# A change to a kernel

A Trainium2 kernel in raw Bass. Each change is traced through the code before it is run; then its result is given, and at the end why.

## The inputs

From the reference program:

~~~python
D_MODEL = 1024
BATCH = 1
SEQ = 512
DEPTH = 1
DEC_BATCH = 8
DEC_SEQ = 1
PAST_LEN = 4096
PAGE_SIZE = 128
D_MIX = D_MODEL
D_SSM = D_MIX // 2
D_GMLP = D_MIX - D_SSM
SSM_GROUP = 16
N_SSM_GROUPS = D_SSM // SSM_GROUP
SSM_STATE = 64
CHUNK = 128
N_GMLP_HEADS = 4
GMLP_HEAD = D_GMLP // N_GMLP_HEADS
N_EXPERT_GROUPS = 4
EXPERTS_PER_GROUP = 8
N_EXPERTS = N_EXPERT_GROUPS * EXPERTS_PER_GROUP
TOP_K_INNER = 2
D_EXPERT = D_MODEL // 2
D_IN = 2 * D_SSM + 2 * D_GMLP
EPS = 1e-6
DT_MIN = 1e-3
DT_MAX = 1e-1
kernel_name = 'hymba_s5_gmlp_hmoe_step'
~~~

The reference program's inputs, by name, type and shape:

~~~text
x_prompt: float32 [1, 512, 1024]
x_sample: float32 [8, 1, 1024]
state_ssm_re: float32 [1, 8, 32, 64]
state_ssm_im: float32 [1, 8, 32, 64]
norm1_g: float32 [1, 1024]
w_in: float32 [1, 1024, 2048]
lam_re: float32 [1, 32, 64]
lam_im: float32 [1, 32, 64]
log_dt: float32 [1, 32]
ssm_b_re: float32 [1, 32, 64, 16]
ssm_b_im: float32 [1, 32, 64, 16]
ssm_c_re: float32 [1, 32, 16, 64]
ssm_c_im: float32 [1, 32, 16, 64]
ssm_d: float32 [1, 32, 16]
gmlp_norm_g: float32 [1, 4, 128]
gmlp_w_s: float32 [1, 4, 128, 128]
gmlp_b_s: float32 [1, 4, 128]
out_norm_ssm_g: float32 [1, 512]
out_norm_gmlp_g: float32 [1, 512]
w_out: float32 [1, 1024, 1024]
norm2_g: float32 [1, 1024]
w_router_group: float32 [1, 1024, 4]
b_router_group: float32 [1, 4]
w_router_expert: float32 [1, 1024, 32]
b_router_expert: float32 [1, 32]
w_gate: float32 [1, 32, 1024, 512]
w_up: float32 [1, 32, 1024, 512]
w_down: float32 [1, 32, 512, 1024]
final_norm_g: float32 [1024]
~~~

## The kernel

This version passes the check below. Parts that the changes do not touch are left out, as marked.

~~~python
import itertools
import math
from contextlib import ExitStack
import concourse.bass as bass
from concourse import mybir
D = 1024
DS = 512
NP_, NS = 512, 8
NTOK = NP_ + NS
NT = 5
ROWS = [128, 128, 128, 128, NS]
KD = D // 128
NQ, NST = 16, 128
T = 4
NB = NP_ // T
# ... lines 16 to 21 left out
DE = 512
C = 64
NX = 2 * NTOK // C
NSLOT, UNIT = 10, 4096
# ... lines 26 to 29 left out
ROW = DE + 4
# ... lines 31 to 37 left out
def build(nc, a, o):
    f32, i32, bf16 = mybir.dt.float32, mybir.dt.int32, mybir.dt.bfloat16
    ALU, ACT, AX = mybir.AluOpType, mybir.ActivationFunctionType, mybir.AxisListType
    ctx = ExitStack()
    with ctx:
# ... lines 43 to 46 left out
        x2_d = nc.dram_tensor("x2_d", (2 * NTOK, ROW), f32, kind="Internal").ap()
        y2_d = nc.dram_tensor("y2_d", (2 * NTOK, D), f32, kind="Internal").ap()
        mem = sb("mem", [128, ARENA + 24928])
# ... lines 50 to 64 left out
        def view(at, *shape):
            return at_word(ARENA + at, *shape)
        QT = at_word(0, NQ, 2, 160)
        MT = at_word(5120, NQ, 128)
        U = at_word(7168, NQ, UC)
# ... lines 70 to 105 left out
        sigT = cut(0, 4, NTOK)
# ... lines 107 to 120 left out
        squared = [cut(0, D), cut(2048, D)]
        x2 = view(12288, NT, D)
        gfb = view(18432, D)
        xg = view(19456, 2, ROW)
        xgT = view(21504, 2, KD, C)
        hT = view(22528, 2, 4, C)
        yst = cut(0, 2, DE)
        y_kept = cut(1024, D)
        gated = cut(2048, 2, DE)
        sg, hh = gated, gated
        yin = ring[:, 6:9, :].rearrange("p s (c n) -> p (s c) n", n=D)
        ident = sb("ident", [128, 128])
        tiny = sb("tiny", [128, 96])
        ss = tiny[:, 34:66].rearrange("p (a n) -> p a n", a=4)
        fx = tiny[:, 66:71]
        epsc = tiny[:, 71:72]
        halfpi = tiny[:, 72:73]
        half_ss, half_mean, second = (tiny[:, 74 + k:75 + k] for k in range(3))
        row_base = tiny[:, 77:78]
        root_of = tiny[:, 78:80]
        g2 = tiny[:, 84:92]
        st = sb("st", [128, 64])
        def early(at, *shape):
            return view(22368 + at, *shape)
        def small(at, *shape):
            return view(23808 + at, *shape)
# ... lines 147 to 158 left out
        isc = small(102, 2).bitcast(i32)
        igx = small(104, 2).bitcast(i32)
        cw = small(106, 2, NT)
# ... lines 162 to 172 left out
        xxg = view(17408, ROW)
        xyst = xxg[:, 0:DE]
        xhT = view(23040, 4, C)
        xxgT = view(23296, KD, C)
        xsg = view(23296, DE)
        xhh = xsg
        xprod = view(17408, 2 * NT, NE)
        xtile = view(17728, 3, 2 * NT)
        xoh = as_bf16(view(17760, NT * (NX + 1))).rearrange("p (k x) -> p k x", k=2 * NT)
        xentry = as_bf16(view(17856, 2 * NT * (NX + 1))).rearrange("p (k x w) -> p k x w", k=2 * NT, w=2)
        xrow = view(18048, 4, NE)
# ... lines 184 to 186 left out
        ids = view(18176, 4, 2 * NE)
        ohb = sb("ohb", [128, NT, 32], bf16)
        trib = sb("trib", [128, 128], bf16)
        oneb = sb("oneb", [128, 128], bf16)
        iof = iot[:, 0:NE]
# ... lines 192 to 203 stand in the diff
        x_in = [sem(f"x_in{u}") for u in range(2)]
        w_full = [sem(f"w_full{s}") for s in range(NSLOT)]
        pk_in, b_in, mid_in = map(sem, "pk_in b_in mid_in".split())
        st_out = sem("st_out")
# ... lines 208 to 224 left out
        n2sq, n2rt, rest_in, x2T_ps, x2T_ev, lg_ps, lg_ev, wr_rdy, rt_rdy = map(
            sem, "n2sq n2rt rest_in x2T_ps x2T_ev lg_ps lg_ev wr_rdy rt_rdy".split())
# ... lines 227 to 237 left out
        y_in = [sem(f"y_in{t}") for t in range(NT)]
        x2_out, root_out, zero_out, tokens_rdy, cw3_rdy, cw_ps, picks_rdy, rest_out, y_last = map(
            sem, "x2_out root_out zero_out tokens_rdy cw3_rdy cw_ps picks_rdy rest_out y_last".split())
        f_acc, f_ps, f_sum, f_sq, f_rt, f_done, f_out = map(sem, "f_acc f_ps f_sum f_sq f_rt f_done f_out".split())
        block = ctx.enter_context(nc.Block())
# ... lines 243 to 251 stand in the diff
        for e in range(1, NE - 2):
            UNITS += [(e, 0), (e, 1), (e - 1, 2)]
        UNITS += [(NE - 3, 2)] + [(e, j) for e in range(NE - 2, NE) for j in range(3)]
        def place_of(e, j):
            q = UNITS.index((e, j))
            before = PRIOR.get(q % NSLOT, 0) + (len(PIECES.get(q % NSLOT, (0,))) - 1 if q >= NSLOT else 0)
            return q % NSLOT, (q // NSLOT + 1 + before) * 16
# ... lines 259 to 269 left out
        def u_copy(ql, e, half):
            ps = (psA, psB)[half]
            src = ps[32 * ql:32 * ql + 32, :, 0:256].rearrange("p (m h) (b j) -> p j m h b", h=2, j=T)[:, 3 - e]
            dst = U[32 * e:32 * e + 32, :, NS:NS + NB].rearrange("p (x l) (h b) -> p l x h b", l=4, h=2)[:, ql, 2 * half:2 * half + 2]
            return dst, src
        U_SAMPLE = {3: 0, 0: NS + NB}
        def u_sample(ql, e, half):
            at, ps = U_SAMPLE[e], (psA, psB)[half]
            src = ps[32 * ql:32 * ql + 32, :, 256:256 + NS].rearrange("p (m h) n -> p h m n", h=2)[:, 1]
            dst = U[32 * e:32 * e + 32, :, at:at + NS].rearrange("p (x l) n -> p l x n", l=4)[:, ql, 2 * half:2 * half + 2]
            return dst, src
# ... lines 281 to 286 stand in the diff
        @block.sync
        def _(sp):
            def unit(s, src):
# ... lines 290 to 293 left out
            for t in range(NT):
                sp.dma_start(x2[0:ROWS[t], t, :], xsrc(t)).then_inc(x_in[t // 3], 16)
# ... lines 296 to 309 left out
            sp.dma_start(y2_d[0:1024, :].rearrange("(a p) n -> p a n", p=128), zeros.unsqueeze(1).to_broadcast([128, 8, D])).then_inc(zero_out, 16)
            sp.dma_start(y2_d[1024:2 * NTOK, :], zeros[0:2 * NTOK - 1024]).then_inc(zero_out, 16)
            sp.wait_ge(ub_ps, 4)
            unit(7, (ring[:, 7, :], a["w_out"][0]))
            def load(q):
                e, j = UNITS[q]
                s = q % NSLOT
                unit(s, (ring[:, s, :], w_dn[e] if j == 2 else w_gu[2 * e + j]))
            def load_blocks(q, k0, k1):
                e, j = UNITS[q]
                s = q % NSLOT
                words = slice(2 * DE * k0, 2 * DE * k1)
                unit(s, (ring[:, s, words], (w_dn[e] if j == 2 else w_gu[2 * e + j])[:, words]))
            def reuse_tile(n):
                sp.wait_ge(x2_out, 16 * max(n + 1, 2))
# ... lines 325 to 327 left out
            def store_x2(n):
                t = ORDER[n]
                sp.wait_ge(o_ev, n + 1)
                sp.dma_start(x2_rows(t)[:, :, 0:DE], x2[0:ROWS[t], t, :].rearrange("p (h n) -> p h n", h=2)).then_inc(x2_out, 16)
            sp.wait_ge(s_ev, NH)
            sp.dma_start(g2, a["norm2_g"]).then_inc(rest_in, 16)
            sp.dma_start(brb[:, 0:NG], a["b_router_group"].to_broadcast([128, NG])).then_inc(rest_in, 16)
            sp.dma_start(brb[:, NG:], a["b_router_expert"].to_broadcast([128, NE])).then_inc(rest_in, 16)
            sp.wait_ge(mixb_rdy, 4)
            sp.dma_start(wr, a["w_router"]).then_inc(rest_in, 16)
# ... lines 338 to 353 left out
            sp.dma_start(x2_rows(3)[:, 0, 0:DE], x2[:, 3, 0:DE]).then_inc(x2_out, 16)
# ... lines 355 to 357 left out
            sp.dma_start(x2_rows(3)[:, 1, 0:DE], x2[:, 3, DE:D]).then_inc(x2_out, 16)
# ... lines 359 to 361 left out
            sp.wait_ge(x2_out, 16 * (NT + 1))
            sp.wait_ge(xg_in[0], 16)
            load_blocks(9, 3, 4)
            def load_piece(q, n):
                e, j = UNITS[q]
                s = q % NSLOT
# ... lines 368 to 371 left out
            load_piece(NSLOT, 0)
            sp.wait_ge(gu_part, 2)
            load_piece(NSLOT, 1)
            sp.wait_ge(gu_half, 1)
            load_piece(NSLOT, 2)
            sp.wait_ge(gu_part, 3)
            load_piece(NSLOT + 1, 0)
            sp.wait_ge(gu_ps, 1)
            load_piece(NSLOT + 1, 1)
            for q in range(NSLOT + 2, 3 * NE):
                e_old, j_old = UNITS[q - NSLOT]
                if j_old == 0:
                    sp.wait_ge(gu_half, e_old + 1)
                elif j_old == 1:
                    sp.wait_ge(gu_ps, e_old + 1)
# ... lines 387 to 413 stand in the diff
            steps = [0]
            def link(ins):
                steps[0] += 1
                ins.then_inc(act_step, 1)
                act.wait_ge(act_step, steps[0])
# ... lines 419 to 424 left out
            def scale_x(k):
                act.wait_ge(in_k[IN_GROUP[k]], 32 * IN_GROUP.count(IN_GROUP[k]))
                A(xTg[:, k, :], xTg[:, k, :], ACT.Copy, scale=g1[:, k:k + 1]).then_inc(xg_rdy, 1)
# ... lines 428 to 434 left out
            A(sc[:, 3, :], sc[:, 0, :], ACT.Exp, scale=4.0)
            A(pw[:, 3], pw[:, 1], ACT.Sin, scale=TWO_PI_IN)
            A(pw[:, 4], pw[:, 1], ACT.Sin, scale=PI_IN).then_inc(trig_rdy, 1)
            for k in range(2, KD):
                scale_x(k)
            for t in range(NT):
                act.wait_ge(x_in[t // 3], X_ROWS[t // 3] * 16)
                ins = A(junk[t][0:ROWS[t]], x2[0:ROWS[t], t, :], ACT.Square, accum_out=st[0:ROWS[t], t:t + 1])
            link(ins)
            A(st[:, 8:13], st[:, 0:5], ACT.Sqrt, scale=1.0 / D, bias=epsc[:, :]).then_inc(rms_rdy, 1)
            act.wait_ge(diag_rdy, 1)
            for t in range(4):
                act.wait_ge(vb_ps, t + 1)
                A(vb[:, t, :], psA[:, t, :], ACT.Gelu, scale=st[:, 16 + t:17 + t]).then_inc(vb_ev, 1)
# ... lines 449 to 453 left out
            def squares(t):
                v = vb[:, t, :] if t < 4 else vbs[0:NS]
                for h in range(NH):
                    A(vsq[:, t, 128 * h:128 * h + 128] if t < 4 else vsq_s[h][0:NS], v[:, 128 * h:128 * h + 128], ACT.Square,
                      accum_out=st[0:ROWS[t], 24 + 4 * t + h:25 + 4 * t + h])
# ... lines 459 to 462 left out
            link(A(vbs[0:NS], vbs[0:NS], ACT.Gelu, scale=st[0:NS, 20:21]))
            squares(4)
            link(A(st[0:1, 63:64], st[0:1, 63:64], ACT.Copy))
            A(st[:, 24:44], st[:, 24:44], ACT.Sqrt, scale=1.0 / 128, bias=epsc[:, :]).then_inc(gr, 1)
# ... lines 467 to 477 left out
            A(r0, r0, ACT.Sin, scale=TWO_PI_IN)
            A(r1, r1, ACT.Sin, scale=-TWO_PI_IN, bias=halfpi[:, :]).then_inc(rot_rdy, 1)
# ... lines 480 to 488 left out
            def decay(w):
                if w:
                    act.wait_ge(dec_used, w)
                A(dec[:, :, 1:NB], sc[:, 3, 4 * w:4 * w + 4].unsqueeze(2).to_broadcast([128, 4, NB - 1]), ACT.Copy).then_inc(dec_rdy, 1)
# ... lines 493 to 508 left out
            def square_b(m):
                act.wait_ge(yb_rdy, m + 1)
                A(sT[:, m, :], uT[:, m, :], ACT.Square).then_inc(sqb_rdy, 1)
# ... lines 512 to 523 left out
            def root_of_sums(ready):
                A(rrow.rearrange("p (a n) -> p a n", a=2), psA[:, 0:2, 0:HALF], ACT.Sqrt, scale=1.0 / DS, bias=epsc[:, :]).then_inc(ready, 1)
# ... lines 526 to 531 left out
            for m in range(4):
                act.wait_ge(ya_rdy, m + 1)
                A(sigT[:, m, :], mixA[:, m, :], ACT.Square).then_inc(sqa_rdy, 1)
# ... lines 535 to 537 left out
            def square(n, t):
                r = ROWS[t]
                act.wait_ge(o_ev, n + 1)
                A(squared[n % 2][0:r], x2[0:r, t, :], ACT.Square, accum_out=ss[0:r, 0, t:t + 1]).then_inc(n2sq, 1)
                act.wait_ge(n2sq, n + 1)
                A(ss[0:r, 1, t:t + 1], ss[0:r, 0, t:t + 1], ACT.Sqrt, scale=1.0 / D, bias=epsc[0:r, :]).then_inc(n2rt, 1)
            def store_root(n, t):
                r = ROWS[t]
                act.wait_ge(rt_rdy, n + 1 if n < NT - 1 else NT + 1)
                act.dma_start(x2_rows(t)[:, :, DE:ROW], x2_root[0:r, t:t + 1, :].to_broadcast([r, 2, 4])).then_inc(root_out, 16)
            def x2T_copy(n, t):
                act.wait_ge(x2T_ps, n + 1)
                r = ROWS[t]
# ... lines 551 to 567 left out
            A(squared[0][:, 0:512], x2[:, 3, 0:512], ACT.Square, accum_out=half_ss).then_inc(n2sq, 1)
# ... lines 569 to 571 left out
            A(squared[0][:, 512:1024], x2[:, 3, 512:1024], ACT.Square, accum_out=ss[:, 0, 3:4]).then_inc(n2sq, 1)
            act.wait_ge(n2sq, NT + 1)
            act.wait_ge(rt_rdy, NT)
            A(ss[:, 1, 3:4], ss[:, 0, 3:4], ACT.Sqrt, scale=1.0 / D, bias=half_mean).then_inc(n2rt, 1)
            act.wait_ge(ex_in, 1)
            A(ex[:, :, :], ex[:, :, :], ACT.Exp).then_inc(ex_out, 1)
            A(fx[:, 0:1], epsc[:, :], ACT.Silu)
            act.wait_ge(xtbl_rdy, 1)
            def further(x0, x1, other):
                with act.If(x0 < x1), act.Fori(x0, x1) as x:
                    act.wait_ge(xx_gu, x + 1)
                    A(xsg[64:128], other[0:64, 1, :], ACT.Silu, scale=xxg[0:64, DE:DE + 1]).then_inc(xx_sg, 1)
# ... lines 584 to 587 left out
            def tile_step(s, i, u, before=True):
# ... lines 589 to 593 left out
                A(sg[64:128, u, :], ps[0:64, 1, :], ACT.Silu, scale=root_of[0:64, u:u + 1]).then_inc(sg_rdy, 1)
# ... lines 595 to 614 left out
            A(sg[64:128, 0, :], psA[0:64, 1, :], ACT.Silu, scale=root_of[0:64, 0:1]).then_inc(sg_rdy, 1)
# ... lines 616 to 619 left out
            A(sg[64:128, 1, :], psB[0:64, 1, :], ACT.Silu, scale=root_of[0:64, 1:2]).then_inc(sg_rdy, 1)
            A(fx[:, 0:1], epsc[:, :], ACT.Sqrt)
            act.wait_ge(hT_ps, NE)
            A(hT[:, 1, :, :], psB[:, 2, 0:256].rearrange("p (k c) -> p k c", k=4), ACT.Copy).then_inc(hT_ev, 1)
            act.wait_ge(dn_ps, NE - 1)
            for h in range(2):
                A(y_kept[0:C, 512 * h:512 * h + 512], psA[64 * h:64 * h + 64, 3, :], ACT.Copy).then_inc(y_last, 1)
            act.wait_ge(dn_ps, NE)
# ... lines 628 to 644 stand in the diff
            steps = [0]
            def link(ins):
                steps[0] += 1
                ins.then_inc(dve_step, 1)
                dve.wait_ge(dve_step, steps[0])
            def tt(out, x, y, op):
                return V.tensor_tensor(out, x, y, op)
            def ts(out, x, s1, s2, op1, op2=None):
                return V.tensor_scalar(out, x, s1, s2, op1) if op2 is None else V.tensor_scalar(out, x, s1, s2, op1, op2)
            V.memset(epsc[:, :], EPS)
            V.memset(halfpi[:, :], math.pi / 2)
            link(V.memset(st[:, :], 1.0))
            V.memset(ss[:, :, :], 1.0).then_inc(ms_rdy, 1)
# ... lines 658 to 660 left out
            e5 = idx[:, 0:5].unsqueeze(1).to_broadcast([128, NQ, 5])
            by5 = lambda v: v.unsqueeze(2).to_broadcast([128, NQ, 5])
# ... lines 663 to 681 left out
            link(V.reciprocal(c[12], c[8]))
# ... lines 683 to 705 left out
            k_r = c[14].unsqueeze(2).to_broadcast([128, NQ, 16])
            k_i = c[15].unsqueeze(2).to_broadcast([128, NQ, 16])
            cmul(Bc[:, 0], Bc[:, 1], k_r, k_i, Bb[:, 0], Bb[:, 1], prod1[:, :, 0, :], prod1[:, :, 1, :])
            Lb = lambda r: Lp[:, r, :, 0:T].unsqueeze(3).to_broadcast([128, NQ, T, 16])
            Bx = lambda r: Bc[:, r].unsqueeze(2).to_broadcast([128, NQ, T, 16])
            def input_map(r):
                link(tt(prod1, Lb(0), Bx(r), ALU.mult))
                link(tt(prod2, Lb(1), Bx(1 - r), ALU.mult))
                for g in range(2):
                    h = slice(64 * g, 64 * g + 64)
# ... lines 716 to 721 left out
            link(V.reciprocal(st[:, 16:21], st[:, 8:13]))
            tt(diag[0:NS, 4, 0:NS], ident[0:NS, 0:NS], st[0:NS, 20:21].to_broadcast([NS, NS]), ALU.mult)
            tt(diag[:, 0:4, :], ident[:, :].unsqueeze(1).to_broadcast([128, 4, 128]),
               st[:, 16:20].unsqueeze(2).to_broadcast([128, 4, 128]), ALU.mult).then_inc(diag_rdy, 1)
            dve.wait_ge(xg_rdy, KD)
            dve.wait_ge(rs_ps, 1)
            tt(hnT[:, :, NP_:NTOK], xTg[:, :, NP_:NTOK], psB[:, 1, 0:NS].unsqueeze(1).to_broadcast([128, KD, NS]),
               ALU.mult).then_inc(hn_rdy, 1)
            for k in range(KD):
                tt(hnT[:, k, 0:NP_], xTg[:, k, 0:NP_], psB[:, 0, :], ALU.mult).then_inc(hn_rdy, 1)
            b4 = c[10].unsqueeze(2).to_broadcast([128, NQ, NB])
            bx = idx.unsqueeze(1).to_broadcast([128, NQ, NB])
# ... lines 734 to 825 left out
            for h in range(NH):
                dve.wait_ge(s_ps, NH)
                tt(sT[:, h, 0:NP_].rearrange("p (c i) -> p c i", c=4), psB[:, h, :].rearrange("p (c i) -> p c i", c=4),
                   bsb[:, h, :].unsqueeze(1).to_broadcast([128, 4, 128]), ALU.add).then_inc(s_ev, 1)
# ... lines 830 to 865 left out
            dve.wait_ge(rest_in, 16 * 4)
# ... lines 867 to 884 left out
            def root(n, t):
                r = ROWS[t]
                dve.wait_ge(n2rt, n + 1)
                V.reciprocal(x2_root[0:r, t, :], ss[0:r, 1, t:t + 1].to_broadcast([r, 4])).then_inc(rt_rdy, 1)
# ... lines 889 to 922 left out
            def place(n, t):
# ... lines 924 to 928 left out
                tt(row_oh[0:r, t], rank_at[0:r].unsqueeze(1).to_broadcast([r, 2, C]),
                   Wp[0:r, t, :].unsqueeze(2).to_broadcast([r, 2, C]), ALU.is_equal).then_inc(slot_rdy, 1)
            for n, t in enumerate(ORDER[0:4]):
                if t < 4:
                    dve.wait_ge(o_ps, n + 1)
                    dve.wait_ge(x_in[t // 3], X_ROWS[t // 3] * 16)
                    x2t = x2[:, t, :].rearrange("p (h n) -> p h n", h=2)
# ... lines 936 to 961 left out
            V.tensor_scalar(half_mean, half_ss, 1.0 / D, EPS, ALU.mult, ALU.add).then_inc(rt_rdy, 1)
# ... lines 963 to 977 left out
            tt(ex[:, :, 0:NG], LG[:, :, 0:NG], R(0).unsqueeze(2).to_broadcast([128, NT, NG]), ALU.subtract)
# ... lines 979 to 990 left out
            link(tt(over, W(Wp).unsqueeze(2).to_broadcast([128, 2 * NT, 8]), thr.unsqueeze(1).to_broadcast([128, 2 * NT, 8]), ALU.is_ge))
            link(V.tensor_reduce(W(Wq), over, AX.X, ALU.add))
            V.tensor_scalar(W(Wm), W(Wq), 0.5, None, ALU.is_lt)
            link(V.scalar_tensor_tensor(W(Wr), W(Wq), float(-C), W(Wp), ALU.mult, ALU.add))
            tt(row_oh.rearrange("p t j c -> p (t j) c"), rank_at.unsqueeze(1).to_broadcast([128, 2 * NT, C]),
               W(Wr).unsqueeze(2).to_broadcast([128, 2 * NT, C]), ALU.is_equal)
            link(tt(xprod, oh12.rearrange("p t j e -> p (t j) e"), d.unsqueeze(1).to_broadcast([128, 2 * NT, NE]), ALU.mult))
            first, tile = xtile[:, 0, :], xtile[:, 1, :]
            link(V.tensor_reduce(first, xprod, AX.X, ALU.add))
# ... lines 1000 to 1002 left out
            link(tt(xoh, iot[:, 0:NX + 1].unsqueeze(1).to_broadcast([128, 2 * NT, NX + 1]),
                    tile.unsqueeze(2).to_broadcast([128, 2 * NT, NX + 1]), ALU.is_equal))
            tt(xentry, xoh.unsqueeze(3).to_broadcast([128, 2 * NT, NX + 1, 2]),
               vals.rearrange("p t j w -> p (t j) w").unsqueeze(2).to_broadcast([128, 2 * NT, NX + 1, 2]), ALU.mult).then_inc(xslot_rdy, 1)
            def gated_by(out, silu, up, root):
                return V.scalar_tensor_tensor(out, up, root, silu, ALU.mult, ALU.mult)
            def turned_rows(out, ps):
                by_half = lambda v: v.rearrange("p (h j) c -> p h j c", h=2)
                return tt(by_half(out), ps.rearrange("p (j h c) -> p h j c", h=2, c=C),
                          by_half(g2.unsqueeze(2).to_broadcast([128, KD, C])), ALU.mult)
# ... lines 1013 to 1045 left out
            link(V.tensor_reduce(R(1), ex[:, :, 0:NG], AX.X, ALU.add))
            link(V.reciprocal(R(2), R(1)))
            link(V.tensor_scalar(R(3), ex[:, :, NG], 1.0, None, ALU.add))
            link(V.reciprocal(R(3), R(3)))
            link(tt(cw[:, 0, :], R(3), R(2), ALU.mult))
            link(tt(cw[:, 1, :], cw[:, 0, :], ex[:, :, NG], ALU.mult))
            left, part = of_last[:, 0], of_last[:, 1]
            by_e = lambda v: v.unsqueeze(3).to_broadcast([128, NT, 2, 2])
            link(tt(left, oh12[:, :, :, NE - 2:NE], by_e(Wm), ALU.mult))
            link(tt(left, left, by_e(cw.rearrange("p j t -> p t j")), ALU.mult))
# ... lines 1056 to 1061 left out
            tile_step(0, 0, early=True)
            dve.wait_ge(zero_out, 32)
            dve.wait_ge(tokens_rdy, 1)
            dve.wait_ge(cw_ps, 1)
# ... lines 1066 to 1074 stand in the diff
                tile_step(i * 2 + 1, 1)
                tile_step(i * 2 + 2, 0)
            tile_step(NE - 3, 1)
            xT_copy(NE - 1, 1)
# ... lines 1079 to 1081 left out
            further(x0, x1, psA, psB, turned=True)
            dve.wait_ge(sg_rdy, NE - 1)
            gated_by(hh[0:64, 0, :], sg[64:128, 0, :], psA[64:128, 1, :], root_of[64:128, 0:1]).then_inc(h_done, 1)
            further(x1, x2_, psB, psA)
# ... lines 1086 to 1121 stand in the diff
            steps = [0]
            def link(ins):
                steps[0] += 1
                ins.then_inc(pool_step, 1)
                pool.wait_ge(pool_step, steps[0])
            def tt(out, x, y, op):
                return G.tensor_tensor(out, x, y, op)
            link(G.memset(ident[:, :], 0.0))
            link(G.affine_select(out=ident[:, :], in_=ident[:, :], compare_op=ALU.not_equal, fill=1.0, base=0,
                                 pattern=[[-1, 128]], channel_multiplier=1))
            G.iota(idx, [[1, NB]], base=0, channel_multiplier=0, allow_small_or_imprecise_dtypes=True).then_inc(consts, 1)
            G.memset(ones_m, 1.0)
            G.memset(dec, 0.0)
            G.memset(QT, 0.0).then_inc(consts, 1)
            pool.wait_ge(ang_rdy, 1)
            G.memset(MT, 0.0)
            G.memset(U[:, :, 0:NS], 0.0)
            G.memset(U[:, :, NS + NB:UC], 0.0).then_inc(consts, 1)
            pool.wait_ge(mid_in, 64)
            G.affine_select(out=WT, in_=WT, compare_op=ALU.is_ge, fill=0.0, base=0,
                            pattern=[[0, NH], [1, 128]], channel_multiplier=-1).then_inc(ws_masked, 1)
            link(G.memset(trib[:, :], 1.0))
            G.memset(oneb[:, :], 1.0)
            G.affine_select(out=trib[:, :], in_=trib[:, :], compare_op=ALU.is_gt, fill=0.0, base=0,
                            pattern=[[1, 128]], channel_multiplier=-1)
            G.iota(iot, [[1, C]], base=0, channel_multiplier=0, allow_small_or_imprecise_dtypes=True).then_inc(iota_rdy, 1)
            pool.wait_ge(ptst_rdy, 1)
            pool.wait_ge(pk_in, 16)
            L1 = [Lp[:, i, :, 1].unsqueeze(1).to_broadcast([128, NS, NQ]) for i in range(2)]
# ... lines 1151 to 1157 left out
            G.memset(H[:, :, :, NS:NS + 1], 0.0).then_inc(h0_rdy, 1)
            pool.wait_ge(s_ev, NH)
            G.memset(zeros, 0.0).then_inc(consts, 1)
            pool.wait_ge(st_out, 16 * 5)
            pool.wait_ge(rta_rdy, 1)
            at = rank_at.rearrange("p (g k i) -> p g k i", g=2, k=16)
            G.iota(at[:, :, :, 0], [[32, 2], [1, 16]], base=0, channel_multiplier=0, allow_small_or_imprecise_dtypes=True)
            G.iota(at[:, :, :, 1], [[32, 2], [-1, 16]], base=31, channel_multiplier=0, allow_small_or_imprecise_dtypes=True)
            for j in range(2):
                ins = G.iota(rowid[:, :, j], [[128, NT]], base=j * NTOK - EMPTY, channel_multiplier=1,
                             allow_small_or_imprecise_dtypes=True)
            ins.then_inc(vals_rdy, 1)
            pool.wait_ge(x2_out, 16 * (NT + 1))
            pool.wait_ge(root_out, 16 * NT)
            pool.wait_ge(tbl_rdy, 1)
            def gather(dst, rows_ap):
                return G.indirect_dma_start(out=dst, out_offset=None, in_=x2_d[:, :],
                                            in_offset=bass.IndirectOffsetOnAxis(ap=rows_ap, axis=0),
                                            bounds_check=2 * NTOK - 1, oob_is_err=False)
            def scatter(src, rows_ap):
                return G.indirect_dma_start(out=y2_d.rearrange("t (h n) -> (t h) n", h=2),
                                            out_offset=bass.IndirectOffsetOnAxis(ap=rows_ap, axis=0),
                                            in_=src, in_offset=None, bounds_check=4 * NTOK - 1, oob_is_err=False)
            def wait_before(signal, count):
                count = count if isinstance(count, int) else pool.to_reg(count)
                pool.wait_ge(tbl_rdy, 1)
                pool.wait_ge(signal, count)
            def fetch_first(s):
                gather(xg[:, s, :], tbl[:, s, 0:1]).then_inc(xg_in[s], 16)
            def fetch(s, u):
                G.tensor_copy(ig[:, u:u + 1], tbl[:, bass.ds(s, 1), 0]).then_inc(ig_rdy, 1)
                wait_before(ig_rdy, s - 1)
                gather(xg[:, u, :], ig[:, u:u + 1]).then_inc(xg_in[u], 16)
            def store(s, n_stored, u):
                stored(pool, n_stored, u)
                G.tensor_copy(isc[:, u:u + 1], tbl[:, bass.ds(s, 1), 1]).then_inc(is_rdy, 1)
                wait_before(y_cp, s + 1)
                pool.wait_ge(is_rdy, s + 1)
                scatter(yst[:, u, :], isc[:, u:u + 1]).then_inc(y_out[u], 16)
            def fetch_further(x):
# ... lines 1198 to 1200 left out
                G.tensor_copy(igx[:, :], tblx[:, bass.ds(x, 1), :].rearrange("c t w -> c (t w)")).then_inc(xx_ig, 1)
# ... lines 1202 to 1221 left out
            G.iota(tokens, [[2, NTOK]], base=0, channel_multiplier=0, allow_small_or_imprecise_dtypes=True).then_inc(tokens_rdy, 1)
            pool.wait_ge(zero_out, 32)
            pool.wait_ge(tokens_rdy, 1)
            pool.wait_ge(xtbl_rdy, 1)
            x_first = pool.value_load(xb[0:1, 1:2], min_val=0, max_val=NX)
# ... lines 1227 to 1232 stand in the diff
                tile_step(i * 2 + 1, i, 1)
                tile_step(i * 2 + 2, i, 0)
            tile_step(NE - 3, NE // 2 - 2, 1)
            store(NE - 3, NE // 2 - 2, 1)
            x0, x1, x2_ = (pool.value_load(xb[0:1, NE - 2 + k:NE - 1 + k], min_val=0, max_val=NX) for k in range(3))
            further(x0, x1)
# ... lines 1239 to 1244 stand in the diff
        @block.tensor
        def _(pe):
            def mm(out, lhsT, rhs, start, stop):
                return nc.tensor.matmul(out, lhsT, rhs, start=start, stop=stop, skip_group_check=True)
            def tr(out, in_):
                p = in_.shape[0]
                b0 = in_.base_partition() if callable(in_.base_partition) else in_.base_partition
                return nc.tensor.transpose(out, in_, ident[b0:b0 + p, b0:b0 + p])
            def keep_busy(n, out=psB[:, 1, 0:128]):
                for k in range(n):
                    mm(out, ident[:, :], ident[:, :], True, True)
            pe.wait_ge(consts, 1)
            keep_busy(9)
            for k in range(KD):
                pe.wait_ge(xg_rdy, k + 1)
                if k == 7:
                    pe.wait_ge(consts, 2)
                    pe.wait_ge(diag_rdy, 1)
                    for t in range(4):
                        mm(psB[:, 0, 128 * t:128 * t + 128], ones_m, diag[:, t, :], True, True)
                    mm(psB[:, 1, 0:NS], ones_m[0:NS], diag[0:NS, 4, 0:NS], True, True).then_inc(rs_ps, 1)
                for t in range(4):
                    ins = mm(psA[:, t, :], xTg[:, k, 128 * t:128 * t + 128], as8(6)[:, k, :], k == 0, k == KD - 1)
                    if k == KD - 1:
                        ins.then_inc(vb_ps, 1)
            for k in range(KD):
                j = k % 4
                ins = mm(psB[32 * j:32 * j + NS, 2, :], xTg[:, k, NP_:NTOK], as8(6)[:, k, :], k < 4, k >= 4)
            ins.then_inc(vbp_ps, 1)
            def to_T(ps, b, w, m, halves, first=None):
                for k in range(KD):
                    if first:
                        pe.wait_ge(first, k + 2)
                    for j, (lo, hi) in enumerate(halves):
                        ins = mm(ps[:, b + j, 0:hi - lo], w[:, k, 128 * m:128 * m + 128], hnT[:, k, lo:hi], k == 0, k == KD - 1)
                return ins
            BLOCKS, EVEN = ((0, 256), (256, NTOK)), ((0, HALF), (HALF, NTOK))
# ... lines 1282 to 1300 left out
            for x in range(4):
                for r in range(3):
                    for j in range(4):
                        q = 4 * x + j
                        out = psA[32 * j:32 * j + 32, 3, 128 * x:128 * x + 128]
                        if r < 2:
                            ins = mm(out, PTst[:, q, r, 0, :], QT[:, q, r, 0:128], r == 0, False)
                        else:
                            ins = mm(out[:, 0:32], Dd[0:32, q, :], ident[0:32, 0:32], False, True)
            ins.then_inc(m_ps, 1)
            def v_wave(w):
                if w:
                    pe.wait_ge(v_used, w)
                for r in range(2):
                    for j in range(4):
                        ins = mm(by_pair(psB)[:, 4 * r + j, 0:YC], PT[:, 4 * w + j, r, :], U[:, 4 * w + j, NS:UC], True, True)
# ... lines 1317 to 1333 left out
            for h in range(NH):
                for t in range(4):
                    ins = mm(psB[:, h, 128 * t:128 * t + 128], vb[:, t, 128 * h:128 * h + 128], WT[:, h, :], True, True)
# ... lines 1337 to 1410 left out
            def count_before(n, t):
# ... lines 1412 to 1417 left out
                mm(out, trib[0:r, 0:r], ohb[0:r, t, :], n == 0, True).then_inc(pre_ps, 1)
# ... lines 1419 to 1485 left out
            def gate_up(out, xT, e, half=None, halfway=None):
                for k in range(KD):
                    if k == 4 and halfway:
                        halfway()
                    unit, count = place_of(e, k // 4)
                    if k % 4 == 0:
                        pe.wait_ge(w_full[unit], count)
# ... lines 1493 to 1504 left out
            def down(out, hT_, e):
                unit, count = place_of(e, 2)
                pe.wait_ge(w_full[unit], count)
# ... lines 1508 to 1511 left out
            def wait_before(signal, count):
                count = count if isinstance(count, int) else pe.to_reg(count)
                pe.wait_ge(slot_rdy, 1)
                pe.wait_ge(signal, count)
# ... lines 1516 to 1570 left out
            def last_weights():
                pe.wait_ge(cw3_rdy, 1)
                for n, (t, j) in enumerate(itertools.product(range(NT), range(2))):
                    r = ROWS[t]
                    ins = mm(psB[0:C, 3, 0:8], row_oh[0:r, t, j, :], cw3[0:r, t, j].rearrange("p e w -> p (e w)"), n == 0, n == 2 * NT - 1)
                ins.then_inc(cw_ps, 1)
            x0, x1 = tile_step(1, x0, x1, halfway=last_weights)
            pe.wait_ge(picks_rdy, 1)
# ... lines 1579 to 1599 left out
            pe.wait_ge(hT_ev, NE - 1)
            down(psA[:, 3, :], hT[:, 0], NE - 2).then_inc(dn_ps, 1)
            pe.wait_ge(h_done, NE)
# ... lines 1603 to 1627 stand in the diff
def kernel(**inputs):
    import numpy as np
    import concourse.bacc as bacc
    from concourse.bass_utils import run_bass_kernel_spmd
# ... lines 1632 to 1636 left out
    halves = [by_row(given[n][0], KD).reshape(NE, 2, 4, 128, DE) for n in ("w_gate", "w_up")]
    given["w_gu"] = np.stack(halves, 2).transpose(0, 1, 4, 3, 2, 5).reshape(2 * NE, 128, UNIT)
# ... lines 1639 to 1643 left out
    given["x_T"] = x_all.T.reshape(KD, 128, NTOK)
    w_in = by_row(given["w_in"][0], KD)
    for j, n in enumerate(("w_xa", "w_ga", "w_ub")):
        given[n] = w_in[:, :, DS * j:DS * j + DS].transpose(1, 0, 2).reshape(128, UNIT)
    given["w_vb"] = w_in[:, :, 3 * DS:]
    given["w_out"] = given["w_out"][0].reshape(2, 4, 128, D).transpose(0, 2, 1, 3).reshape(2, 128, UNIT)
# ... lines 1650 to 1668 left out
    outs = [nc.dram_tensor(f"out_{i}", s, mybir.dt.float32, kind="ExternalOutput").ap() for i, s in enumerate(_OUTS)]
# ... lines 1670 to 1675 left out
~~~

## The check

Each version is built for the chip and then run in the instruction-level simulator with its race detector on. The run must end, and the outputs must be finite and agree with the reference within bounds. A version can fail by a data race, a semaphore race, a deadlock, NaN or inf, wrong values, a read of memory that it has not written, or a refusal by the build. The simulator fills memory that was never written with NaN and refuses most reads of bytes that still belong to an earlier tile. The race detector takes semaphore waits and drains, with what follows from them, as order. Queue order serves between TensorE's matmuls and transposes, except in the row-tile case below; on another engine it does not order a compute instruction's write after an earlier compute instruction's read, whatever the distance. It also counts as data races, when nothing orders them, two engines on one PSUM bank and 32-partition quadrant, reads included; two matmuls from different row tiles of one tiling mode into one bank and quadrant; and two Pool instructions in which different Q7 cores both read or both write the same 16 partitions, the cores being counted from each operand's start partition. A wait on an engine's compute instruction covers its earlier compute instructions. Most reads of SBUF or PSUM bytes last written under another tensor's name are refused, padding included.

## Change 1, to the kernel above

~~~diff
--- before.py
+++ after.py
@@ -192,12 +192,16 @@
         xb = sb("xb", [1, NE + 1], i32)
         zeros = at_word(46656, D)
         ylast = y_kept[64:128]
-        picks = view(20488, NTOK)
+        picks = view(20488, NP_ + 32)
         tokens = cut(1024, NTOK)[64:128]
         x2_root = tiny[:, 0:20].rearrange("p (t w) -> p t w", w=4)
         of_last = small(1016, 2, NT, 2, 2)
         cw3 = as_bf16(small(1056, NT * 2 * 4)).rearrange("p (t j e w) -> p t j e w", t=NT, j=2, e=2)
         tok_cw = tiny[64:128, 92:96]
+        WQ = D // 4
+        xq, yq0, yq1, gfq = (view(16384 + WQ * k, WQ) for k in range(4))
+        cwq, sumq, rootq, scaleq = tiny[:, 20:22], tiny[:, 22:23], tiny[:, 23:24], tiny[:, 24:25]
+        same_row = st[:, 0:32]
         psA = ctx.enter_context(nc.psum_tensor("psA", [128, 4, 512], f32))
         psB = ctx.enter_context(nc.psum_tensor("psB", [128, 4, 512], f32))
         in_k = [sem(f"in_k{k}") for k in range(KD // 2)]
@@ -243,9 +247,9 @@
         w_gu = a["w_gu"]
         w_dn = a["w_down"]
         ORDER = (0, 4, 1, 2, 3)
-        LAST_ORDER = (0, 1, 4, 2, 3)
-        LAST_PS = [psA[:, 0:2, :], psA[:, 2:4, :], psB[:, 0:2, :], psA[:, 0:2, :], psB[0:NS, 2:4, :]]
-        IN_PSUM = (0, 1)
+        LAST_PS = [psA[:, 0:2, :], psA[:, 2:4, :], psB[:, 0:2, :], psA[:, 0:2, :], psB[:, 2, 0:D // 4]]
+        ROW_SUMS = psB[:, 3, 0:1]
+        IN_PSUM = (0, 3)
         PRIOR = {6: 2, 7: 3 + 1, 9: 3}
         PIECES = {0: ((0, 1), (1, 2), (2, 4)), 1: ((0, 2), (2, 4))}
         UNITS = [(0, 0), (0, 1)]
@@ -281,6 +285,8 @@
         own = {0: psA[:, 2:4, :], 1: psB[:, 0:2, :], 2: psB[:, 2:4, :], 3: psA[:, 2:4, :], 4: psA[:, 0:2, :]}
         def x2_rows(t):
             return x2_d[256 * t:256 * t + 2 * ROWS[t], :].rearrange("(p h) n -> p h n", h=2)
+        def halves(v):
+            return v.rearrange("p (a n) -> p a n", a=2)
         def stored(eng, n, u):
             if not isinstance(n, int) or n > 0:
                 eng.wait_ge(y_out[u], n * 16)
@@ -387,27 +393,36 @@
                 else:
                     sp.wait_ge(dn_ps, e_old + 1)
                 load(q)
+                if q == 2 * NSLOT:
+                    sp.wait_ge(tokens_rdy, 2)
+                    for k in range(4):
+                        at = slice(32 * k, 32 * k + NS)
+                        sp.dma_start(gfq[at], a["final_norm_g"][WQ * k:WQ * k + WQ].unsqueeze(0).to_broadcast([NS, WQ])).then_inc(rest_in, 16)
+                        sp.dma_start(xq[at], x2_d[2 * NP_:2 * NTOK, WQ * (k % 2):WQ * (k % 2) + WQ].rearrange("(r h) n -> r h n", h=2)[:, k // 2]).then_inc(y_in[4], 16)
             sp.dma_start(gfb, a["final_norm_g"].unsqueeze(0).to_broadcast([128, D])).then_inc(rest_in, 16)
             sp.wait_ge(gu_ps, NE - 2)
             sp.wait_ge(dn_ps, NE - 2)
+            sp.wait_ge(rest_out, 1)
             def residual(t):
                 sp.dma_start(x2[0:ROWS[t], t, :].rearrange("p (h n) -> p h n", h=2), x2_rows(t)[:, :, 0:DE]).then_inc(y_in[t], 16)
-            for t in LAST_ORDER[0:3]:
+            for t in range(2):
                 residual(t)
-            sp.wait_ge(rest_out, 1)
+            sp.wait_ge(rest_out, 2)
             for u in range(2):
                 sp.wait_ge(y_out[u], 16 * (NE // 2 - 1))
-            for n, t in enumerate(LAST_ORDER):
-                if n >= 3:
+            for t in range(4):
+                if t >= 2:
                     residual(t)
                 for c in range(2):
                     r0 = c * NTOK + t * 128
                     sp.dma_start(yin[0:ROWS[t], 2 * t + c, :], y2_d[r0:r0 + ROWS[t], :]).then_inc(y_in[t], 16)
-            for n, t in enumerate(LAST_ORDER):
-                sp.wait_ge(f_done, n + 1)
-                dst = o[0][0, t * 128:(t + 1) * 128, :] if t < 4 else o[1].rearrange("b l d -> (b l) d")
-                sp.dma_start(dst, x2[0:ROWS[t], t, :]).then_inc(f_out, 16)
-            sp.wait_ge(f_out, 16 * NT)
+            for q in range(4):
+                for c in range(2):
+                    sp.dma_start((yq0, yq1)[c][32 * q:32 * q + NS], y2_d[c * NTOK + NP_:c * NTOK + NTOK, WQ * q:WQ * q + WQ]).then_inc(y_in[4], 16)
+            for t in range(4):
+                sp.wait_ge(f_done, t + 1 if t < 3 else NT)
+                sp.dma_start(o[0][0, t * 128:(t + 1) * 128, :], x2[:, t, :]).then_inc(f_out, 16)
+            sp.wait_ge(f_out, 16 * 8)
         @block.scalar
         def _(act):
             A = nc.scalar.activation
@@ -628,17 +643,24 @@
             act.wait_ge(picks_rdy, 1)
             for h in range(2):
                 A(ylast[:, 512 * h:512 * h + 512], psB[64 * h:64 * h + 64, 3, :], ACT.Copy).then_inc(y_last, 1)
-            for n, t in enumerate(LAST_ORDER):
-                r = ROWS[t]
-                if t in IN_PSUM:
-                    act.wait_ge(f_ps, n + 1)
-                    total = LAST_PS[t]
-                else:
-                    act.wait_ge(f_sum, n + 1 - len(IN_PSUM))
-                    total = x2[0:r, t, :].rearrange("p (a n) -> p a n", a=2)
-                A(yin[0:r, 2 * t, :].rearrange("p (a n) -> p a n", a=2), total, ACT.Square, accum_out=fx[0:r, t:t + 1]).then_inc(f_sq, 1)
-                act.wait_ge(f_sq, n + 1)
-                A(ss[0:r, 2, t:t + 1], fx[0:r, t:t + 1], ACT.Sqrt, scale=1.0 / D, bias=epsc[0:r, :]).then_inc(f_rt, 1)
+            def root_of_sum(t, total):
+                A(halves(yin[:, 2 * t, :]), total, ACT.Square, accum_out=fx[:, t:t + 1]).then_inc(f_sq, 1)
+                act.wait_ge(f_sq, t + 1 if t == 0 else t + 2)
+                A(ss[:, 2, t:t + 1], fx[:, t:t + 1], ACT.Sqrt, scale=1.0 / D, bias=epsc[:, :]).then_inc(f_rt, 1)
+            act.wait_ge(f_ps, 1)
+            root_of_sum(0, LAST_PS[0])
+            act.wait_ge(f_sum, 1)
+            A(yq0, xq, ACT.Square, accum_out=sumq).then_inc(f_sq, 1)
+            for t in (1, 2):
+                act.wait_ge(f_sum, t + 1)
+                root_of_sum(t, halves(x2[:, t, :]))
+            act.wait_ge(f_ps, 5)
+            A(rootq, ROW_SUMS, ACT.Sqrt, scale=1.0 / D, bias=epsc[:, :]).then_inc(f_rt, 1)
+            act.wait_ge(f_ps, 6)
+            root_of_sum(3, LAST_PS[3])
+            act.wait_ge(f_done, 4)
+            for q in range(4):
+                act.dma_start(o[1].rearrange("b l d -> (b l) d")[:, WQ * q:WQ * q + WQ], xq[32 * q:32 * q + NS]).then_inc(f_out, 16)
         @block.vector
         def _(dve):
             V = nc.vector
@@ -1066,9 +1088,14 @@
             V.tensor_copy(tok_cw[:, 0:2], tbl[0:C, NE - 2:NE, 0])
             link(V.tensor_reduce(tok_cw[:, 2:4], psB[0:C, 3, 0:8].rearrange("c (e w) -> c e w", e=2)[:, :, 0:3], AX.X, ALU.add))
             def picks_of(k):
-                return V.tensor_scalar(picks[64 * k:64 * k + 64], tokens, tok_cw[:, k:k + 1], tok_cw[:, 2 + k:3 + k], ALU.is_equal, ALU.mult)
+                return V.tensor_scalar(picks[64 * k:64 * k + 64, 0:NTOK], tokens, tok_cw[:, k:k + 1], tok_cw[:, 2 + k:3 + k], ALU.is_equal, ALU.mult)
             picks_of(0)
             picks_of(1).then_inc(picks_rdy, 1)
+            dve.wait_ge(tokens_rdy, 2)
+            V.tensor_reduce(same_row, ident[:, :].rearrange("p (q r) -> p r q", q=4), AX.X, ALU.add)
+            for q in range(4):
+                ins = V.tensor_copy(cwq[32 * q:32 * q + NS], cw[0:NS, :, 4])
+            ins.then_inc(picks_rdy, 1)
             tile_step(1, 1)
             tile_step(2, 0)
             with dve.Fori(1, NE // 2 - 2) as i:
@@ -1086,36 +1113,39 @@
             dve.wait_ge(sg_rdy, NE)
             gated_by(hh[0:64, 1, :], sg[64:128, 1, :], psB[64:128, 1, :], root_of[64:128, 1:2]).then_inc(h_done, 1)
             def add_rows(t):
-                r = ROWS[t]
-                dve.wait_ge(y_in[t], 48)
+                dve.wait_ge(y_in[t], 48 if t < 4 else 64 + 128)
+                acc, rows, by = ((x2[:, t, :], yin[:, 2 * t:2 * t + 2, :], cw[:, :, t]) if t < 4
+                                 else (xq, view(16384 + WQ, 2, WQ), cwq))
                 for j in range(2):
-                    ins = V.scalar_tensor_tensor(x2[0:r, t, :], yin[0:r, 2 * t + j, :], cw[0:r, j, t:t + 1], x2[0:r, t, :],
-                                                 ALU.mult, ALU.add)
+                    ins = V.scalar_tensor_tensor(acc, rows[:, j], by[:, j:j + 1], acc, ALU.mult, ALU.add)
                     if j == 0:
                         link(ins)
                 ins.then_inc(f_acc, 1)
-            for t in LAST_ORDER:
+            for t in range(4):
                 add_rows(t)
-            def add_kept(n, t):
-                dve.wait_ge(f_ps, n + 1)
-                dve.wait_ge(f_acc, n + 1)
-                x2t = x2[0:ROWS[t], t, :].rearrange("p (a n) -> p a n", a=2)
-                tt(x2t, x2t, LAST_PS[t], ALU.add).then_inc(f_sum, 1)
-            def scaled(n, t):
-                r = ROWS[t]
-                total = LAST_PS[t] if t in IN_PSUM else x2[0:r, t, :].rearrange("p (a n) -> p a n", a=2)
-                dve.wait_ge(f_rt, n + 1)
-                link(V.reciprocal(ss[0:r, 3, t:t + 1], ss[0:r, 2, t:t + 1]))
-                V.scalar_tensor_tensor(x2[0:r, t, :].rearrange("p (a n) -> p a n", a=2), total, ss[0:r, 3, t:t + 1],
-                                       gfb[0:r].rearrange("p (a n) -> p a n", a=2), ALU.mult, ALU.mult).then_inc(f_done, 1)
-            dve.wait_ge(rest_in, 16 * 5)
-            for n in range(2):
-                scaled(n, n)
-            add_kept(2, LAST_ORDER[2])
-            for n in range(3, NT):
-                add_kept(n, LAST_ORDER[n])
-                scaled(n - 1, LAST_ORDER[n - 1])
-            scaled(NT - 1, LAST_ORDER[NT - 1])
+            def add_kept(t, count):
+                dve.wait_ge(f_ps, count)
+                dve.wait_ge(f_acc, t + 1)
+                total = halves(x2[:, t, :]) if t < 4 else xq
+                tt(total, total, LAST_PS[t], ALU.add).then_inc(f_sum, 1)
+            def scaled(t, count):
+                dve.wait_ge(f_rt, count)
+                link(V.reciprocal(ss[:, 3, t:t + 1], ss[:, 2, t:t + 1]))
+                V.scalar_tensor_tensor(halves(x2[:, t, :]), LAST_PS[t] if t in IN_PSUM else halves(x2[:, t, :]), ss[:, 3, t:t + 1],
+                                       halves(gfb), ALU.mult, ALU.mult).then_inc(f_done, 1)
+            dve.wait_ge(rest_in, 16 * 9)
+            scaled(0, 1)
+            dve.wait_ge(picks_rdy, 2)
+            add_rows(4)
+            add_kept(4, 2)
+            add_kept(1, 3)
+            add_kept(2, 4)
+            scaled(1, 2)
+            scaled(2, 3)
+            dve.wait_ge(f_rt, 4)
+            link(V.reciprocal(scaleq, rootq))
+            V.scalar_tensor_tensor(xq, xq, scaleq, gfq, ALU.mult, ALU.mult).then_inc(f_done, 1)
+            scaled(3, 5)
         @block.gpsimd
         def _(pool):
             G = nc.gpsimd
@@ -1227,6 +1257,10 @@
             with pool.If(x_first > 0):
                 fetch_further(0)
             tile_step(0, 0, 0, before=False)
+            pool.wait_ge(x2_out, 16 * (NT + 1))
+            G.memset(view(16384, 4 * WQ), 0.0)
+            G.memset(picks[:, NTOK:NP_ + 32], 0.0)
+            G.memset(cwq, 0.0).then_inc(tokens_rdy, 1)
             tile_step(1, 0, 1)
             tile_step(2, 0, 0)
             with pool.Fori(1, NE // 2 - 2) as i:
@@ -1239,6 +1273,7 @@
             with pool.If(x1 < x2_):
                 fetch_further(x1)
             further(x1, x2_)
+            G.memset(isc[:, 0:1], 0).then_inc(rest_out, 1)
             with pool.If(x2_ > 0):
                 wait_before(xx_out, x2_ * 16)
             G.memset(igx[:, 0:1], 0).then_inc(rest_out, 1)
@@ -1603,25 +1638,33 @@
             h_T(psB[:, 2, :], hh[0:64, 1, :]).then_inc(hT_ps, 1)
             pe.wait_ge(hT_ev, NE)
             down(psB[:, 3, :], hT[:, 1], NE - 1).then_inc(dn_ps, 1)
+            def kept(t, halves=(0, 1)):
+                for h in halves:
+                    if t == 0:
+                        pe.wait_ge(y_last, 3 + h)
+                    ins = mm(LAST_PS[t][:, h, :], picks[:, 128 * t:128 * t + 128], y_kept[:, 512 * h:512 * h + 512], t not in IN_PSUM, True)
+                ins.then_inc(f_ps, 1)
+            pe.wait_ge(tokens_rdy, 2)
+            pe.wait_ge(picks_rdy, 2)
             def rest(t):
                 pe.wait_ge(f_acc, t + 1)
                 for h in range(2):
                     mm(LAST_PS[t][:, h, :], ident[:, :], x2[:, t, 512 * h:512 * h + 512], True, False)
-            def kept(n, t):
-                for h in range(2):
-                    if n == 0:
-                        pe.wait_ge(y_last, 3 + h)
-                    ins = mm(LAST_PS[t][:, h, :], picks[:, 128 * t:128 * t + ROWS[t]], y_kept[:, 512 * h:512 * h + 512], t not in IN_PSUM, True)
-                ins.then_inc(f_ps, 1)
             rest(0)
             pe.wait_ge(y_last, 2)
-            kept(0, 0)
-            rest(1)
-            kept(1, 1)
-            kept(2, LAST_ORDER[2])
-            kept(3, LAST_ORDER[3])
+            kept(0)
+            for q in range(4):
+                ins = mm(LAST_PS[4][32 * q:32 * q + 32], picks[:, NP_:NP_ + 32], y_kept[:, WQ * q:WQ * q + WQ], True, True)
+            ins.then_inc(f_ps, 1)
+            kept(1)
+            kept(2)
             pe.wait_ge(f_done, 1)
-            kept(4, LAST_ORDER[4])
+            rest(3)
+            pe.wait_ge(f_sq, 2)
+            for q in range(4):
+                ins = mm(ROW_SUMS[32 * q:32 * q + 32], same_row, sumq, True, True)
+            ins.then_inc(f_ps, 1)
+            kept(3)
 _NAMES = ['x_prompt', 'x_sample', 'x_T', 'w_xa', 'w_ga', 'w_ub', 'w_vb', 'pack', 'b_T', 'c_T', 'ws_T', 'gmlp_norm_g',
           'gmlp_b_s', 'w_out', 'norm2_g', 'w_router', 'b_router_group', 'b_router_expert', 'w_gu', 'w_down', 'final_norm_g']
 _OUTS = [(1, NP_, D), (NS, 1, D), (128, NQ), (128, NQ), (128, NS, NQ), (128, NS, NQ), (1, NS, 1, DS)]
~~~

### Trace

1. Inventory, in diff order.
 - Names: `picks` grows to 544 words. Four 256-word views sit at 16384. `cwq`, `sumq`, `rootq` and `scaleq` sit in `tiny[:, 20:25]`, and `same_row` is `st[:, 0:32]`.
 - Orders: `LAST_PS[4]` becomes psB bank 2, `ROW_SUMS` is psB bank 3, and `IN_PSUM` is (0, 3).
 - A helper `halves` is added.
 - SP: eight DMAs at q = 20, split `rest_out` waits, eight sample `y` DMAs, new output loop.
 - ACT: new order of squares and roots, four output DMAs.
 - DVE: `same_row`, `cwq`, a new tail.
 - Pool: three memsets raising `tokens_rdy`, and a memset of `isc[:, 0:1]` raising `rest_out`.
 - PE: quartered sample sum, row-sum matmuls, new order.

2. Space. `x2 = view(12288, NT, D)` ends at 17408, so `view(16384, 4 * WQ)` is exactly tile 4 of `x2`. `xxg` starts at 17408. `xg` ends at 19456 + 1032 = 20488, and `picks` covers 20488 to 21032, below `xgT` at 21504. `tiny[:, 20:25]` lies between `x2_root` (0:20) and `ss` (34:66). Left-out lines could name other views there; no printed one overlaps.

3. Is tile 4 of `x2` free when Pool clears it? Pool waits `x2_out` 96, and it has already waited `root_out` 80 and `tbl_rdy`. The stores, the squares and the routing of tile 4 precede those. SP writes `xq` and `gfq` only after `tokens_rdy` 2, so those loads follow the clear.

4. DMA layout. `x2_d[1024:1040, ...]` split as (r h) gives [8, 2, 256], and index `k // 2` selects the half. For k = 3 that is half 1, columns 256:512, which is features 768:1024. `y_in[4]` gets 4 + 8 DMAs, 192 = `64 + 128`. `rest_in` gets 4 + 4 + 1, hence 16 * 9. The DVE wait for 64 lies ahead of the routing that the q = 20 loads depend on.

5. Can the new `tokens_rdy` 2 waits hang? Pool raises it after `tile_step(0, 0, 0, before=False)`. DVE waits after its own tile 0 step, and SP after load 20. The inner lines of Pool's step are left out; its visible parts `fetch` and `value_load` need only earlier signals. No printed cycle appears.

6. Unused rows of each quadrant. The memsets zero `xq`, `yq0`, `yq1`, `gfq` and `cwq`, and picks columns 520:544. Rows 8 to 31 therefore carry 0, and the root becomes sqrt(EPS), which is finite. DVE writes `cwq[32q:32q+8]` after `tokens_rdy` 2, and reads it after `picks_rdy` 2. Those copies have one input each, so their partition move raises no two-input quadrant matter.

7. `same_row[p, r]` sums `ident[p, 32q + r]` over q, so it is 1 where p mod 32 = r. With K = 128 the matmul gives each row the sum of its four quarters. PE waits `picks_rdy` 2, which covers the earlier reduce, and `f_sq` 2 for `sumq`. The fp32 output is [32, 1] at partitions 0, 32, 64 and 96: legal column tiles, with separate zero regions per quadrant, as the Trainium skill's page "PSUM — Partial Sum Buffer" states.

8. PSUM hand-over. psA banks 0 and 1 hold tile 0. ACT reads them before `f_rt` 1, DVE reads them before `f_done` 1, and PE waits for that before `rest(3)`. psB bank 3 was read for `ylast`; PE waits `y_last` 4 in `kept(0)`. psB bank 2 was read for `hT`, covered by `hT_ev` NE. psA bank 3 is covered by `y_last` 2. Nothing writes psB bank 2 after `f_ps` 2.

9. Counts.
 - `f_ps`: tile 0 = 1, tile 4 = 2, tile 1 = 3, tile 2 = 4, row sums = 5, tile 3 = 6.
 - `f_acc`: 1 to 4, then 5 for the samples.
 - `f_sum`: tile 4 = 1, tile 1 = 2, tile 2 = 3.
 - `f_sq`: 1, xq 2, then 3, 4, 5, which matches `t + 2`.
 - `f_rt`: 1, 2, 3, rootq 4, tile 3 = 5.
 - `f_done`: 1, 2, 3, samples 4, tile 3 = 5; SP uses NT for t = 3 and ACT waits 4.
 - `f_out`: 4 + 4 = 8.
 All agree with their waits.

10. Ring. `yin` tiles 0 to 7 use slots 6 and 7, whose last units are q = 86 and 87, both of expert 29. `gu_ps` and `dn_ps` at NE - 2 = 30 cover them.

11. The new Pool line `G.memset(isc[:, 0:1], 0).then_inc(rest_out, 1)`. Who reads `isc[:, 0:1]` last? Each store does `scatter(yst[:, u, :], isc[:, u:u + 1]).then_inc(y_out[u], 16)`. Stores run for s = 0 to 29, so u = 0 holds s = 0, 2, ..., 28: fifteen scatters. The fifteenth ends with `y_out[0]` = 240.

12. Does Pool wait for that 240? `store(NE - 3, NE // 2 - 2, 1)` calls `stored(pool, 14, 1)`, which waits `y_out[1]` 224: the other buffer. Its `y_cp` 30 and `is_rdy` 30 waits concern the copy into `yst[:, 1]` and Pool's own tensor_copy. The only printed wait for 240 is SP's `sp.wait_ge(y_out[u], 16 * (NE // 2 - 1))`, which orders nothing on Pool and itself follows `rest_out` 2. The bodies of `further` are left out, but their names (`xx_out`, `igx`, `xyst`) are a separate set, and their loops may run zero times.

13. Could `is_rdy` 30 cover the scatter's offset read? It covers earlier Pool engine instructions, whereas the scatter is a DMA finished only by its semaphore. The Trainium skill's page "DMA: Bandwidth & Descriptors" names the full completion increment as the ordering that an author has. The kernel treats the read that way: `stored(pool, n_stored, u)` stands directly before the tensor_copy that rewrites `isc[:, u]`. The old `igx` memset likewise follows an `xx_out` wait. The new memset has no such guard.

14. Correction of scope for step 13: if the offset read is booked to Pool at issue, the `is_rdy` wait would order it and the line would be harmless. The Trainium skill does not say when offsets are read.

15. Weighing. The arithmetic, PSUM order, counts and fresh memory all close on quoted lines. The remaining place is the write of `isc[:, 0:1]` against the fifteenth u = 0 scatter. It lacks the `y_out[0]` wait on any schedule, and the race detector goes by order, not distance. The forecast is a data race on `isc`, with a pass as the alternative if the offset read counts as done at issue.

Verdict before the run: it fails with a data race (chance of passing: 45 in 100).

### Result

The version failed with a data race.

~~~text
RaceCondition: Single-core race (core 0)
WRITE(mem) without proper synchronization with prior op READ(mem) that updates y_out0 to 240, but this WRITE only waited on y_out0 >= 224.
Prior Instruction I-2977 :  PL DMACopy out=[dt.float32@y2_d_set:[[512, 2080], [1, 512]]] in=[dt.float32@front_c_set:[[3072, 128], [1, 512]], dt.int32@mem_set+48486:[[49504, 128], [1, 1]], R[Pool_val_2079_2975]] queue=qPoolDynamic mode=Copy oob_is_err=False cce_op=AluOpType.bypass single_packet=False ant_dge_precooked=False  update:S[y_out0]+=16
Current Instruction I-3130 :  PL Memset out=[dt.int32@mem_set+48486:[[49504, 128], [1, 1]]] mode=Const constant=0  update:S[rest_out]++1
~~~

## Trying a fix

Steps 11 and 12 found it: `mem_set+48486` is `isc[:, 0:1]`, read by the scatter that brings `y_out0` to 240. The memset holds only 224, from `store(28, 14, 0)`. Pool must wait for 240 directly before that memset; the `igx` memset already has its `xx_out` guard.

~~~diff
--- before.py
+++ after.py
@@ -1274,4 +1274,5 @@
                 fetch_further(x1)
             further(x1, x2_)
+            pool.wait_ge(y_out[0], 16 * (NE // 2 - 1))
             G.memset(isc[:, 0:1], 0).then_inc(rest_out, 1)
             with pool.If(x2_ > 0):
~~~

The count 16 * 15 = 240 is reached by fifteen scatters that Pool has already issued, so the wait orders the memset after the last offset read and cannot wait on anything behind itself. `rest_out` keeps its counts of 1 and 2. The remaining risk is a second fault in the new tail, whose sums, PSUM reuse and output stores run mostly after this memset. The printed counts there agree, so a pass is likely. Chance of passing: 84 in 100.

The patched version passed the check.

The run confirms that Pool's wait for 240 removes the reported race and that the tail after it raises no other fault in the check; the patched version was not run on a chip. The patch cures the fault. It gives up an overlap: `rest_out` 1, and with it SP's `residual` loads of tiles 0 and 1, now comes after the scatter of s = 28. The `igx` memset needs no mending.

## Why change 1 failed

The deciding rule is borne out by the message: the read of an indirect DMA's offsets counts as part of the DMA and ends with its semaphore increment. A wait on Pool's own later compute instructions does not cover it. Before the change, the printed writes of `isc[:, u:u + 1]` were the tensor_copies in `store`, each behind `stored(pool, n_stored, u)`.

Whether a chip would be harmed is unclear: Q7 cores generate the descriptors, and they may have finished with the offsets before the later memset.

The trace in hindsight. Steps 11 to 13 decided it, and they hold. The recounts hold as well: 15 × 16 = 240, 14 × 16 = 224, `rest_in` 144, `y_in[4]` 192, `f_out` 8 increments, `picks` 20488 to 21032, and q = 86 and 87 both of expert 29. The result settles the doubt of step 14: the checker does not book the offset read as done at issue, and `is_rdy` does not cover it. Steps 2, 5 and 12 rested partly on left-out lines: other views in `tiny`, Pool's step body, and the body of `further`. The 224 in the message shows that no left-out line on the path that ran raised Pool's wait on `y_out[0]` above 224. The call `store(28, 14, 0)`, named in the fix, is itself in left-out lines; it is inferred from the printed calls and agrees with the 224. The pass of the patched version bears out the counts of step 9 in the check.

To carry over. When a write is added on any engine, a signalling memset included, check whether its target is read by a DMA that may still be in flight, the offsets of an indirect DMA included. The write must be ordered after that DMA's read; a wait for the full count of the DMA's own semaphore, or what follows from one, does it.
